# A change to a kernel

A Trainium2 kernel in raw Bass for eight cores. Each change is traced through the code before it is run; then its result is given, and at the end why.

## The inputs

From the reference program:

~~~python
D_MODEL = 1024
BATCH = 8
SEQ = 2048
DEPTH = 2
CHUNK = 64
Q_BLOCK = 128
N_A = DEPTH // 2
N_B = DEPTH - N_A
CONV_W = 3
N_HEADS = 8
QK_NOPE = 128
QK_ROPE = 64
V_HEAD = 128
Q_LORA = 384
KV_LORA = 256
D_FF = 2816
ROPE_THETA = 10000.0
EPS = 1e-6
NEG_INF = -1e30
MAX_POS_OFFSET = 8192
kernel_name = 'yoco_shortconv_mla_convffn'
def setup_inputs(seed: int = 0) -> dict:
    key = jax.random.key(seed)
    ks = jax.random.split(key, 32)
    f32 = jnp.float32
    resid = (2 * DEPTH) ** -0.5
    def w(k, shape, fan_in, extra=1.0):
        return jax.random.normal(k, shape, f32) * (fan_in ** -0.5) * extra
    def gain(k, shape):
        return 1.0 + 0.02 * jax.random.normal(k, shape, f32)
    x = jax.random.normal(ks[0], (BATCH, SEQ, D_MODEL), f32)
    offsets = jax.random.randint(ks[1], (BATCH, 1), 0, MAX_POS_OFFSET, dtype=jnp.int32)
    positions = offsets + jnp.arange(SEQ, dtype=jnp.int32)[None, :]
    return {
        'x': x,
        'positions': positions,
        'attn_norm': gain(ks[2], (DEPTH, D_MODEL)),
        'ffn_norm': gain(ks[3], (DEPTH, D_MODEL)),
        'final_norm': gain(ks[4], (D_MODEL,)),
        'sc_w_in': w(ks[5], (N_A, D_MODEL, 3 * D_MODEL), D_MODEL),
        'sc_conv_w': w(ks[6], (N_A, CONV_W, D_MODEL), CONV_W),
        'sc_w_out': w(ks[7], (N_A, D_MODEL, D_MODEL), D_MODEL, resid),
        'kv_in_norm': gain(ks[8], (D_MODEL,)),
        'w_dkv': w(ks[9], (D_MODEL, KV_LORA), D_MODEL),
        'kv_latent_norm': gain(ks[10], (KV_LORA,)),
        'w_kr': w(ks[11], (D_MODEL, QK_ROPE), D_MODEL),
        'w_uk': w(ks[12], (KV_LORA, N_HEADS * QK_NOPE), KV_LORA),
        'w_uv': w(ks[13], (KV_LORA, N_HEADS * V_HEAD), KV_LORA),
        'w_dq': w(ks[14], (N_B, D_MODEL, Q_LORA), D_MODEL),
        'q_latent_norm': gain(ks[15], (N_B, Q_LORA)),
        'w_uq': w(ks[16], (N_B, Q_LORA, N_HEADS * (QK_NOPE + QK_ROPE)), Q_LORA),
        'w_o': w(ks[17], (N_B, N_HEADS * V_HEAD, D_MODEL), N_HEADS * V_HEAD, resid),
        'ffn_w_up': w(ks[18], (DEPTH, D_MODEL, 2 * D_FF), D_MODEL),
        'ffn_conv_w': w(ks[19], (DEPTH, CONV_W, D_FF), CONV_W),
        'ffn_conv_b': 0.02 * jax.random.normal(ks[20], (DEPTH, D_FF), f32),
        'ffn_w_down': w(ks[21], (DEPTH, D_FF, D_MODEL), D_FF, resid),
    }
~~~

## The kernel

This version passes the check below. Parts that the changes do not touch are left out, as marked.

~~~python
import contextlib
import math
import numpy as np
import concourse.bass as bass
import concourse.mybir as mybir
from concourse.bass_utils import run_bass_kernel_spmd
F32 = mybir.dt.float32
BF16 = mybir.dt.bfloat16
I32 = mybir.dt.int32
ALU = mybir.AluOpType
AF = mybir.ActivationFunctionType
S = 2048
D = 1024
NTT = 4
TT = 512
DFF = 2816
NHC = 22
GRP = 4
NHEAD = 8
EPS = 1e-6
SCALE = 192.0 ** -0.5
TWO_PI = 2.0 * math.pi
PI_LIM = 3.1415925
K = 1024
VW = 130
HSLOT = 12 * K + 16 * VW * 2
C_ATTN = 0
C_FFN = 16
C_FINAL = 32
C_KVIN = 40
C_KVLAT = 48
C_QLAT = 50
C_SCW = 56
C_FCW = 80
C_FCB = 212
C_INVF = 256
C_SIGN = 257
C_BIAS = 258
C_NCOL = 264
GROUPS = [(g0, min(g0 + GRP, NHC)) for g0 in range(0, NHC, GRP)]
LASTG = len(GROUPS) - 1
class Signal:
    def __init__(self, sem, known):
        self.sem = sem
        self.known = known
        self.value = 0
        self.after = {}
    def up(self, event, by=1):
        self.value += by
        assert event not in self.after, event
        self.after[event] = self.value
        return self.sem, by
    def at(self, event):
        return self.sem, (0 if self.known is None else self.known[event])
class Engine:
    def __init__(self, q):
        self.q = q
        self.seen = {}
    def wait_ge(self, sem, value):
        if value > self.seen.get(sem.name, 0):
            self.q.wait_ge(sem, value)
            self.seen[sem.name] = value
class Banks:
    def __init__(self):
        self.bank = {}
        self.before = {}
        self.holder = {}
        self.rings = {}
    def ring(self, name, ids):
        self.rings[name] = [list(ids), 0]
    def resize(self, name, n):
        ids, i = self.rings[name]
        b = ids[(i - 1) % len(ids)] if i else -1
        self.rings[name] = [list(range(n)), (b + 1) % n if b < n else 0]
    def take(self, name, product):
        r = self.rings[name]
        b = r[0][r[1] % len(r[0])]
        r[1] += 1
        self.bank[product] = b
        self.before[product] = self.holder.get(b)
        self.holder[b] = product
def closing(nm, n):
    out = [[] for _ in range(n)]
    out[0] = [("sq", nm, 6, 2), ("sqm", nm, 4, 2)]
    out[1] = [("sqm", nm, 6, 2)]
    out[2] = [("fin", nm)]
    for c in range(8):
        out[3 + c * (n - 3) // 8].append(("sc", nm, c))
    return out
def plan():
# ... lines 91 to 95 left out
    def put(*some):
        for st in some:
            kind = st[0]
            if kind == "sqm":
                if st[2] == 0:
                    bk.take("mb" if st[1][0] in ("lq", "lk") else "nb", ("norm", st[1]))
            elif kind in ("unit", "oc", "up", "down", "lat", "kr", "krj"):
                bk.take("mb", st)
            elif kind in ("qx", "qn", "kn", "qp", "vh", "turn"):
                bk.take(ring["main"], st)
            elif kind == "score":
                bk.take("s", st)
            elif kind == "pv" and st[3] == 0:
                bk.take("o", ("o",) + st[1:3] + (0,))
                bk.take("o", ("o",) + st[1:3] + (1,))
            steps.append(st)
    def fill(lists, i):
        if i < len(lists):
            put(*lists[i])
    def squares(nm):
        return [("sq", nm, c, 2) for c in (0, 2, 4, 6)]
    def sums(nm):
        return [("sqm", nm, c, 2) for c in (0, 2, 4, 6)]
    def scales(nm):
        return [("sc", nm, c) for c in range(8)]
    def opened(nm):
        return [[("sq", nm, 6, 2), ("sqm", nm, 4, 2)], [("sqm", nm, 6, 2)], [("fin", nm)] + scales(nm)]
    def out_tiles(which, tt, nm, beside=()):
        for oc in range(8):
            put(("oc", which, oc, tt))
            fill(beside, oc)
            if oc in (3, 5, 7):
                put(("sq", nm, oc - 3, 2))
            if oc in (5, 7):
                put(("sqm", nm, oc - 5, 2))
    def unit(j, tt, beside=()):
        for gi in range(3):
            put(("unit", j, tt, gi))
            fill(beside, gi)
        put(("conv", j, tt))
    def beside_units(nm):
        q, m, sc = squares(nm), sums(nm), scales(nm)
        return [[q[0:1], q[1:2] + m[0:1], q[2:3] + m[1:2]], [q[3:4] + m[2:3], m[3:4], [("fin", nm)]],
                [sc[0:3], sc[3:6], sc[6:8]], []]
    def unit_by_chunks(j, tt, beside=()):
        for gi in range(3):
            bk.take("mb", ("unit", j, tt, gi))
        for i in range(4):
            put(("chunks", j, tt, i))
            fill(beside, i)
        put(("conv", j, tt))
    n0, n1 = ("n0", 0), ("n0", 1)
# ... lines 148 to 153 left out
    unit_by_chunks(2, 0, [[], [], [], squares(n1)])
    put(*sums(n1)[0:3])
    unit_by_chunks(3, 0, [[], sums(n1)[3:4] + [("fin", n1)] + scales(n1)])
    for tt in (1, 2):
        f = beside_units(("n0", tt + 1))
        for j in range(4):
            if (j, tt) == (0, 1):
                unit_by_chunks(j, tt, f[j])
            else:
                unit(j, tt, f[j])
    again = scales(("n0", 0))
    for j in range(4):
        unit(j, 3, [[], again[2 * j:2 * j + 1], again[2 * j + 1:2 * j + 2]])
        if j < 2:
            put(("win", j + 4))
    bk.resize("mb", 8)
    for j in range(4, 8):
        for tt in range(NTT):
# ... lines 172 to 175 left out
    def proj_stage(which, n):
        for tt in range(NTT):
            out_tiles(which, tt, (n, tt), closing((n, tt - 1), 8) if tt else ())
    def ffn(l, first, opening):
        fillers = []
        lag = []
        def up(j, tt, downs=()):
            put(("up", l, j, tt, 0))
            if opening:
                put(*opening.pop(0))
            put(("up", l, j, tt, 1))
            if opening:
                put(*opening.pop(0))
            put(("taps", l, j, tt))
            while lag:
                put(lag.pop(0))
            gate = ("gate", l, j, tt)
            if downs:
                put(*downs)
                put(gate)
            else:
                lag.append(gate)
            for _ in range(2):
                if fillers:
                    put(fillers.pop(0))
        put(("dn", l, 0), ("dn", l, 1))
        for gi in range(LASTG + 1):
            g0, g1 = GROUPS[gi]
            if l == 0 and gi in (0, 1, 2):
                put(("stage", gi))
            if l == 0 and gi == 3:
                fillers.extend(("rot", tt, i) for tt in range(NTT) for i in range(9))
            todo = [("down", l, gi - 1, tt, oc) for tt in range(NTT) for oc in range(8)] if 0 < gi < LASTG else []
            per = len(todo) // ((g1 - g0) * NTT)
            for j in range(g0, g1):
                for tt in range(NTT):
                    ds, todo = todo[:per], todo[per:]
                    if (j, tt) == (0, 0):
                        put(("edge", l))
                        up(0, 0)
                    else:
                        up(j, tt, ds)
                    if (j, tt) == (0, 1):
                        bk.resize("mb", 8)
                if j + 3 < NHC:
                    put(("wup", l, j + 3))
            if 0 < gi < LASTG:
                put(("dn", l, gi + 1))
        put(*fillers)
        put(*lag)
        bk.resize("mb", 6)
# ... lines 227 to 229 left out
    def kvq(tt, beside):
        for i, c in enumerate((2, 3, 4, 0, 1)):
            put(("lat", tt, c))
            fill(beside, i)
        put(("kr", tt), ("table", tt))
        fill(beside, 5)
        q, k = ("lq", tt), ("lk", tt)
        return [[("sq", q, 0, 2)], [("sq", q, 2, 1), ("sqm", q, 0, 2), ("krj", tt)],
                [("sq", k, 0, 2), ("sqm", q, 2, 1)], [("fin", q), ("sqm", k, 0, 2)],
                [("fin", k), ("sc", q, 0), ("sc", q, 1)], [("sc", q, 2), ("sc", k, 0), ("sc", k, 1)]]
# ... lines 240 to 243 left out
    lat = kvq(0, closing(("n2", 2), 6))
    out_tiles("down0", 3, ("n2", 3), lat)
    put(("wa", "uq", 0), ("wa", "qr", 0), ("wa", "uv"), ("wa", "uq", 1), ("wa", "qr", 1))
    lat = kvq(1, closing(("n2", 3), 6))
    lat = kvq(2, lat)
    lat = kvq(3, lat)
    def head_pieces(hd):
        pair, out = (hd + 1) // 2, []
        for tt in range(NTT):
            some = [(kind, hd, tt) for kind in ("qn", "kn", "vh")]
            if hd == 0:
                some = [("qx", 0, tt)] + some[:2] + [("qp", 0, tt)] + some[2:]
            elif pair < NHEAD // 2 and tt // 2 == (hd + 1) % 2:
                some = [("qx", pair, tt)] + some[:2] + [("qp", pair, tt)] + some[2:]
            out += some
        if hd + 2 < NHEAD:
            out.append(("wa", "uq", hd + 2))
        if hd in (0, 2):
            out.append(("wa", "qr", hd // 2 + 2))
        return out
    put(("blank", 0))
    for i, p in enumerate(head_pieces(0)):
        put(p)
        fill(lat, i)
    put(("blank", 1))
    blocks = [(hd, qt, kb) for hd in range(NHEAD) for qt in range(NTT) for kb in range(4 * qt + 4)]
    ring["main"] = "m7"
    look = 2
    pieces, turns = [], []
    for j in range(look):
        put(("score",) + blocks[j])
    for i, (hd, qt, kb) in enumerate(blocks):
        if qt == 0 and kb == 0:
            put(*pieces)
            pieces = head_pieces(hd + 1) if hd + 1 < NHEAD else []
            start, n_pieces = i, len(pieces)
            if hd == NHEAD - 1:
                put(*[("wo", oc) for oc in range(8)])
                put(*[("wup", 1, j) for j in range(3)])
        if i + look < len(blocks):
            if blocks[i + look][0] != hd:
                put(*pieces)
                pieces = []
            put(("score",) + blocks[i + look])
        if pieces and (i - start) * n_pieces >= (n_pieces - len(pieces)) * 37:
            put(pieces.pop(0))
        put(("pv", hd, qt, kb))
        if turns and i >= turns[0][0]:
            put(turns.pop(0)[1])
        if kb == 4 * qt + 1:
            put(("even", hd, qt, 0))
        elif kb == 4 * qt + 3:
            put(("even", hd, qt, 1))
            turns.append((i + 2, ("turn", hd, qt)))
    put(*[st for _, st in turns])
    proj_stage("w_o", "n3")
    ffn(1, False, opened(("n3", 3)))
    for tt in range(NTT):
# ... lines 302 to 304 left out
    for some in opened(("n4", 3)):
# ... lines 306 to 308 left out
def build_once(known):
    nc = bass.Bass("TRN2", target_bir_lowering=False)
    steps, bk = plan()
    def dram(name, shape, dt, kind="ExternalInput"):
        return nc.dram_tensor(name, shape, dt, kind=kind).ap()
    xT_d = dram("xT", [NTT, 128, 8 * TT], F32)
# ... lines 315 to 330 left out
    with contextlib.ExitStack() as stack:
        class Mem:
            def __init__(self, name, nbytes):
                h = stack.enter_context(nc.sbuf_tensor("sb_" + name, [128, nbytes // 2], BF16))
                self.view = {BF16: h[:, :], F32: h[:, :].bitcast(F32), I32: h[:, :].bitcast(I32)}
            def at(self, off, n, dt=BF16, p0=0, p1=128):
                sz = 2 if dt == BF16 else 4
                return self.view[dt][p0:p1, off // sz: off // sz + n]
        hbuf = Mem("h", 64 * K)
        A = Mem("A", 32 * K)
        B = Mem("B", 2 * HSLOT + 2 * VW)
# ... lines 342 to 346 left out
        E = Mem("E", 18 * K)
# ... lines 348 to 352 left out
        banks = [stack.enter_context(nc.psum_tensor("ps%d" % i, [128, TT], F32)) for i in range(8)]
        def signal(name):
            sig = Signal(stack.enter_context(nc.semaphore(name)), None if known is None else known[name])
            signals[name] = sig
            return sig
        signals = {}
        pe_done = signal("pe_done")
        act_done = signal("act_done")
        dve_done = signal("dve_done")
        pool_done = signal("pool_done")
        cst_in, cb_in, pos_in = signal("cst_in"), signal("cb_in"), signal("pos_in")
        x_in = [[signal("x%d_in_%d" % (t, i)) for i in range(4 if t < 2 else 1)] for t in range(NTT)]
        win_in = [signal("win_in_%d" % i) for i in range(2)]
        win_part = [[signal("win%d_part_%d" % (j, i)) for i in range(4)] for j in range(4)]
# ... lines 367 to 374 left out
        cos_moved = [signal("cos_moved_%d" % t) for t in range(NTT)]
        kr_moved = signal("kr_moved")
        wo_in = [signal("wo_in_%d" % i) for i in range(8)]
        out_done = signal("out_done")
        def ccol(i):
            return cst.at(4 * i, 1, F32)
        ccol_eps = ccol(C_NCOL - 1)
        ones = cb.at(0, 128)
        Jm = cb.at(256, 128)
        ident = cb.at(512, 128)
        swap = cb.at(768, 128)
        def bank(product, lo=0, hi=TT, p0=0, p1=128):
            return banks[bk.bank[product]][p0:p1, lo:hi]
        def H(c, tt, n=1):
            return hbuf.at((tt * 8 + c) * 2 * K, n * TT, F32)
        def As(c, tt):
            return A.at((tt * 8 + c) * K, TT)
        def Bs(r, tt):
            return B.at((r * 4 + tt) * K, TT)
        def win_slot(j):
            i = (0, 1, 2, 3, 0, 1, 0, 1)[j]
            return i, (W2.at(0, 3072), W2.at(6 * K, 3072), W3.at(0, 3072), W3.at(6 * K, 3072))[i]
        def panel(oc):
            return W4.at(oc * 2 * K, 1024)
        def up_slot(j):
            return W3.at((j % 3) * 4 * K, 2048)
        def dn_slot(gi):
            g0, g1 = GROUPS[gi]
            return W4.at((gi % 2) * 8 * K, (g1 - g0) * 1024).rearrange("p (j n) -> p j n", j=g1 - g0)
        def ab(j, tt):
            return Bs(((j // GRP) % 2) * 4 + j % GRP, tt)
        def T0(tt):
            return W2.at(tt * 2 * K, TT, F32)
# ... lines 408 to 415 left out
        def wuq_slot(hd):
            return W4.at(4 * K + (hd % 2) * 768, 384).rearrange("p (k n) -> p k n", k=3)
        def wqr_slot(pair):
            return W4.at(4 * K + 1536 + (pair % 2) * 768, 384).rearrange("p (k n) -> p k n", k=3)
        def sines(tt):
            return A.at((tt * 8 + 6) * K, TT, F32)
        def qcos(tt):
            return E.at((10 + 2 * (tt % 2)) * K, TT, F32)
        def qsin(tt):
            return E.at((16 + tt % 2) * K, TT)
        def qrope(pair, lo, n):
            return B.at((pair % 2) * HSLOT + 8 * K + 32 * VW + 2 * lo, n)
        def krope(hd, lo, n):
            return W1.at(2 * lo, n) if hd % 2 else W2.at(8 * K + 2 * lo, n)
        def ckv(c, tt):
            return Dg.at((c * 4 + tt) * K, TT)
        def cq(c, tt):
            return W3.at((c * 4 + tt) * K, TT)
        def kr(tt, p1=128):
            return W2.at(8 * K + tt * K, TT, BF16, 0, p1)
        def raw(tt, c, n=1):
            return (E.at(c * 2 * K, n * TT, F32), B.at(HSLOT + 2 * c * K, n * TT, F32))[tt % 2]
        def HB(hd, r, lo, n, p0=0, p1=128):
            return B.at((hd % 2) * HSLOT + r * 4 * K + 2 * lo, n, BF16, p0, p1)
        def values(hd):
            return B.at((hd % 2) * HSLOT + 8 * K, 16 * VW).rearrange("p (b n) -> p b n", b=16)
        def values_first(hd):
            at = (hd % 2) * HSLOT // 2 + 4 * K
            v = B.view[BF16]
            return bass.AP(v.tensor, v.offset + at, [list(v.ap[0]), [HSLOT - at, 2], [1, 129]])
        def flat_out(hd, qt, qb=0, n=4):
            return E.at(8 * K + ((hd * NTT + qt) % 2) * K + qb * 256, n * 128)
        def pt(i):
            return E.at(i * K, TT)
        def nsrc(nm, c, n=1):
            st, tt = nm
            return raw(tt, 2 + c, n) if st == "lq" else raw(tt, c, n) if st == "lk" else H(c, tt, n)
        def ndst(nm, c):
            st, tt = nm
            return cq(c, tt) if st == "lq" else ckv(c, tt) if st == "lk" else H(c, tt) if st == "n4" else As(c, tt)
        def ninv(nm):
            if nm == ("n0", 0):
                return E.at(8 * K, TT, F32)
            return {"lq": B.at(HSLOT + 11 * K, TT, F32), "lk": B.at(HSLOT + 13 * K, TT, F32)}.get(nm[0], rsb.at(0, TT, F32))
        rsq = E.at(10 * K, TT, F32)
        N_CHUNKS = {"lq": 3, "lk": 2}
        N_FEAT = {"lq": 384.0, "lk": 256.0}
        N_GAIN = {"n0": C_ATTN, "n1": C_FFN, "n2": None, "n3": C_FFN + 8, "n4": C_FINAL, "lq": C_QLAT, "lk": C_KVLAT}
        sq_no = {}
        for st in steps:
# ... lines 466 to 468 left out
        def sq_slot(st):
            return sq.at((sq_no[st] % 2) * 2 * K, st[3] * TT)
        def drained(product):
            on_act = act_done.known is not None and ("read", product) in act_done.known
            return (act_done if on_act else dve_done).at(("read", product))
        exp_no = {}
        for st in steps:
# ... lines 476 to 478 left out
        for st in exp_no:
# ... lines 480 to 484 left out
        def tensor(q):
            pe = Engine(q)
            def bank_free(product):
                if bk.before[product] is not None:
                    pe.wait_ge(*drained(bk.before[product]))
            for st in steps:
                kind = st[0]
                if kind == "sqm":
                    _, nm, c0, n = st
                    product = ("norm", nm)
                    if c0 == 0:
                        pe.wait_ge(*cb_in.at("cb"))
                        bank_free(product)
                    pe.wait_ge(*act_done.at(("sq",) + st[1:]))
                    for i in range(n):
                        ins = q.matmul(bank(product), ones, sq_slot(("sq",) + st[1:])[:, i * TT:(i + 1) * TT],
                                       start=(c0 + i == 0), stop=(c0 + i == N_CHUNKS.get(nm[0], 8) - 1))
                    ins.then_inc(*pe_done.up(st))
                elif kind == "unit":
# ... lines 504 to 506 left out
                    for i in range(4):
                        pe.wait_ge(*(win_part[j][i].at("w") if j < 4 else win_in[slot].at(j)))
                    bank_free(st)
                    for k in range(8):
                        pe.wait_ge(*dve_done.at(("sc", ("n0", tt), k)))
                        ins = q.matmul(bank(st), wv[:, k, (1, 2, 0)[gi], :], As(k, tt), start=(k == 0), stop=(k == 7))
                    ins.then_inc(*pe_done.up(st))
                elif kind == "chunks":
                    _, j, tt, i = st
                    wv = win_slot(j)[1].rearrange("p (k t n) -> p k t n", k=8, t=3)
                    pe.wait_ge(*win_part[j][i].at("w"))
                    for k in (2 * i, 2 * i + 1):
                        pe.wait_ge(*dve_done.at(("raw", k) if tt == 0 else ("sc", ("n0", tt), k)))
                        for gi in range(3):
                            if k == 0:
# ... lines 522 to 526 left out
                elif kind == "oc" and st[1] in ("w_out", "w_o"):
# ... lines 528 to 534 left out
                    for k in range(8):
                        if which == "w_out":
                            src = Bs(k, tt)
                            pe.wait_ge(*dve_done.at(("z", k, tt)))
                        else:
                            src = As(k, tt)
                            pe.wait_ge(*dve_done.at(("read", ("turn", k, tt))))
                        ins = q.matmul(bank(st), wv[:, k, :], src, start=(k == 0), stop=(k == 7))
                    ins.then_inc(*pe_done.up(st))
                elif kind == "up":
# ... lines 545 to 548 left out
                    for k in range(8):
                        pe.wait_ge(*dve_done.at(("sc", (("n1", "n3")[l], tt), k)))
                        ins = q.matmul(bank(st), wv[:, k, half, :], As(k, tt), start=(k == 0), stop=(k == 7))
                    ins.then_inc(*pe_done.up(st))
# ... lines 553 to 638 left out
                elif kind == "pv":
                    _, hd, qt, kb = st
                    c0 = max(0, 128 * (kb - 4 * qt))
                    pe.wait_ge(*dve_done.at(("read", ("vh", hd, kb // 4))))
                    pe.wait_ge(*act_done.at(st))
                    for qb in range(c0 // 128, 4):
                        o = ("o", hd, qt, qb // 2)
# ... lines 646 to 651 left out
                        else:
                            ins = q.matmul(bank(o, lo, lo + 129), p, values(hd)[:, kb, 0:129], start=False,
                                           stop=(qb % 2 == 1 and kb == 4 * qt + qb))
                    ins.then_inc(*pe_done.up(st))
                elif kind == "turn":
                    _, hd, qt = st
                    bank_free(st)
                    for qb in range(4):
                        pe.wait_ge(*dve_done.at(("read", ("o", hd, qt, qb // 2))))
                        ins = q.matmul(bank(st, qb * 128, (qb + 1) * 128), flat_out(hd, qt, qb, 1), ident,
                                       start=True, stop=True)
                    ins.then_inc(*pe_done.up(st))
        def scalar(q):
            act = Engine(q)
            for st in steps:
                kind = st[0]
                if kind == "sq":
# ... lines 669 to 671 left out
                    for c in range(c0, c0 + n):
                        if nm[0] == "n0":
                            act.wait_ge(*x_in[nm[1]][c // 2 if nm[1] < 2 else 0].at("x"))
                        elif nm[0] == "lq":
                            act.wait_ge(*act_done.at(("read", ("lat", nm[1], 2 + c))))
# ... lines 677 to 747 left out
        for st in steps:
# ... lines 749 to 753 left out
        for st in steps:
# ... lines 755 to 761 left out
        def vector(q):
# ... lines 763 to 766 left out
            def add_to_h(product, oc, tt):
                dve.wait_ge(*pe_done.at(product))
                if ("h", oc, tt) in dve_done.after:
                    dve.wait_ge(dve_done.sem, dve_done.after[("h", oc, tt)])
                q.tensor_tensor(out=H(oc, tt), in0=bank(product), in1=H(oc, tt), op=ALU.add).then_inc(
                    *dve_done.up(("read", product)))
                dve_done.after[("h", oc, tt)] = dve_done.value
            def evict(product, dst, p1=128):
                dve.wait_ge(*pe_done.at(product))
                q.tensor_copy(out=dst, in_=bank(product, 0, TT, 0, p1)).then_inc(*dve_done.up(("read", product)))
            for st in steps:
                kind = st[0]
                if kind == "raw":
                    c = st[1]
                    dve.wait_ge(*x_in[0][c // 2].at("x"))
                    q.tensor_scalar(out=As(c, 0), in0=H(c, 0), scalar1=ccol(C_ATTN + c), scalar2=None,
                                    op0=ALU.mult).then_inc(*dve_done.up(st))
                elif kind == "sc":
                    _, nm, c = st
                    dve.wait_ge(*act_done.at(("fin", nm)))
                    if nm == ("n0", 0):
                        dve.wait_ge(*pe_done.at(("unit", 3, 0, 2)))
                    col = N_GAIN[nm[0]]
                    if col is None:
                        q.tensor_tensor(out=ndst(nm, c), in0=nsrc(nm, c), in1=ninv(nm), op=ALU.mult).then_inc(
                            *dve_done.up(st))
                    else:
                        q.scalar_tensor_tensor(out=ndst(nm, c), in0=nsrc(nm, c), scalar=ccol(col + c), in1=ninv(nm),
                                               op0=ALU.mult, op1=ALU.mult).then_inc(*dve_done.up(st))
                elif kind == "conv":
                    _, j, tt = st
# ... lines 798 to 831 left out
                        q.tensor_tensor(out=y, in0=y, in1=ninv(("n0", 0)), op=ALU.mult).then_inc(
                            *dve_done.up(("y normed", j)))
# ... lines 834 to 904 left out
                elif kind == "kr":
                    dve.wait_ge(*pe_done.at(st))
                    dve.wait_ge(*act_done.at(("sin", st[1])))
                    q.tensor_tensor(out=RTk, in0=bank(st), in1=T0(st[1]), op=ALU.mult).then_inc(
                        *dve_done.up(("read", st)))
                elif kind == "krj":
                    evict(st, kr(st[1], 64), 64)
                elif kind == "blank":
                    q.memset(values(st[1])[:, :, 128:129], 1.0).then_inc(*dve_done.up(st + ("ones",)))
                    if st[1] == 0:
                        q.memset(B.at(2 * HSLOT, VW), 0.0).then_inc(*dve_done.up("zero block"))
                        dve.wait_ge(*dve_done.at(("sc", ("lk", 2), 1)))
                        for d in range(4):
                            q.memset(E.at((3 + d) * K + 256 * d, 64, BF16, 64, 128), 0.0).then_inc(
                                *dve_done.up(("zero p", d)))
                elif kind == "qx":
                    _, pair, tt = st
                    if pair or tt >= 2:
                        dve.wait_ge(*dve_done.at(("read", ("qp", pair, tt - 2) if tt >= 2 else ("qp", pair - 1, tt + 2))))
                    dve.wait_ge(*pe_done.at(st))
                    dve.wait_ge(*cos_moved[tt].at("cos"))
# ... lines 926 to 933 left out
                elif kind == "qp":
                    _, pair, tt = st
                    dve.wait_ge(*pe_done.at(st))
                    dve.wait_ge(*dve_done.at(("cos part", pair, tt)))
                    q.tensor_tensor(out=qrope(pair, tt * TT, TT), in0=bank(st), in1=qcos(tt), op=ALU.add).then_inc(
                        *dve_done.up(("read", st)))
                elif kind == "vh":
# ... lines 941 to 943 left out
                elif kind == "even":
                    _, hd, qt, half = st
                    o = ("o", hd, qt, half)
                    n = hd * NTT + qt
                    inv = hal.at(((2 * n + half) % 4) * 8, 2, F32)
                    if n >= 2:
                        dve.wait_ge(*pe_done.at(("turn", (n - 2) // NTT, (n - 2) % NTT)))
                    dve.wait_ge(*pe_done.at(("pv", hd, qt, 4 * qt + 2 * half + 1)))
                    q.reciprocal(out=inv, in_=bank(o, 128, 258)[:, ::129]).then_inc(*dve_done.up(("inv", hd, qt, half)))
                    dve.wait_ge(*dve_done.at(("inv", hd, qt, half)))
                    for i in range(2):
                        ins = q.tensor_scalar(out=flat_out(hd, qt, 2 * half + i, 1),
                                              in0=bank(o, i * 129, i * 129 + 128), scalar1=inv[:, i:i + 1],
                                              scalar2=None, op0=ALU.mult)
                    ins.then_inc(*dve_done.up(("read", o)))
                elif kind == "turn":
                    if st[1] >= 6:
                        dve.wait_ge(*dve_done.at(("read", ("qx", 3, 3))))
                    evict(st, As(*st[1:]))
        def gpsimd(q):
            pool = Engine(q)
            def fold(name, dst, off, ncol, gcol):
                for k in range(8):
                    q.tensor_scalar(out=dst[:, k, :], in0=W2.at(off + k * ncol * 4, ncol, F32), scalar1=ccol(gcol + k),
                                    scalar2=None, op0=ALU.mult).then_inc(*pool_done.up(("fold", name, k)))
            def load_win(j):
                slot, w = win_slot(j)
                q.dma_start(out=w, in_=win_d[j], max_dma_last_dim=4096).then_inc(*win_in[slot].up(j, 16))
            def load_parts(j):
                for i in range(4):
                    q.dma_start(out=win_slot(j)[1][:, i * 768:(i + 1) * 768], in_=win_d[j, :, i * 768:(i + 1) * 768],
                                max_dma_last_dim=4096).then_inc(*win_part[j][i].up("w", 16))
                    if (j, i) == (0, 1):
                        q.dma_start(out=cb.at(0, 512), in_=cb_d[:, :], max_dma_last_dim=4096).then_inc(
                            *cb_in.up("cb", 16))
            load_parts(0)
            pool.wait_ge(*x_in[0][2].at("x"))
            load_parts(1)
            load_parts(2)
            pool.wait_ge(*x_in[1][2].at("x"))
            load_parts(3)
            pool.wait_ge(*x_in[3][0].at("x"))
            q.dma_start(out=W4.at(0, 8 * K).rearrange("p (o n) -> p o n", o=8), in_=wout_d.rearrange("o p n -> p o n"),
                        max_dma_last_dim=4096).then_inc(*wout_in.up("w_out", 16))
            for st in steps:
                kind = st[0]
                if kind == "win":
                    j = st[1]
                    pool.wait_ge(*pe_done.at(("unit", {4: 0, 5: 1, 6: 4, 7: 5}[j], 3, 2)))
                    load_win(j)
                elif kind == "wup":
                    _, l, j = st
                    if j >= 3:
                        pool.wait_ge(*pe_done.at(("up", l, j - 3, 3, 1)))
                    elif l == 0:
                        pool.wait_ge(*pe_done.at(("unit", 3, 3, 2)))
                    else:
                        pool.wait_ge(*pe_done.at(("qn", NHEAD - 1, 3)))
                    q.dma_start(out=up_slot(j), in_=wup_d[l, j], max_dma_last_dim=4096).then_inc(
                        *wup_in[j % 3].up((l, j), 16))
                elif kind == "dn":
                    _, l, gi = st
                    g0, g1 = GROUPS[gi]
                    if gi >= 2:
                        pool.wait_ge(*pe_done.at(("down", l, gi - 2, 3, 7)))
                    else:
                        pool.wait_ge(*pe_done.at(("oc", ("w_out", "w_o")[l], 7, 3)))
                    q.dma_start(out=dn_slot(gi), in_=wdn_d[l, g0:g1].rearrange("j p n -> p j n"),
                                max_dma_last_dim=4096).then_inc(*dn_in[gi % 2].up((l, gi), 16))
                elif kind == "stage" and st[1] == 1:
                    pool.wait_ge(*cst_in.at("cst"))
                    pool.wait_ge(*kvst_in[0].at("w"))
                    fold("dkv", wdkv, 0, 256, C_KVIN)
                    pool.wait_ge(*kvst_in[1].at("w"))
                    fold("kr", wkr, 8 * K, 128, C_KVIN)
                elif kind == "stage" and st[1] == 2:
                    pool.wait_ge(*kvst_in[2].at("w"))
                    fold("dq", wdq, 0, 384, C_ATTN + 8)
                elif kind == "wa":
                    if st[1] == "uk":
                        pool.wait_ge(*pe_done.at(("down", 0, 3, 3, 7)))
                        q.dma_start(out=wuk, in_=wuk_d[:, :], max_dma_last_dim=4096).then_inc(*wuk_in.up("w_uk", 16))
                    elif st[1] == "uv":
                        pool.wait_ge(*pe_done.at(("oc", "down0", 7, 3)))
# ... lines 1028 to 1040 left out
                elif kind == "krj" and st[1] == 3:
                    pool.wait_ge(*pe_done.at(("lat", 3, 1)))
                    q.memset(W1.at(0, S, BF16, 0, 64), 0.0).then_inc(*pool_done.up("zero odd kr"))
                elif kind == "wo":
                    oc = st[1]
                    pool.wait_ge(*pe_done.at(("vh", NHEAD - 1, 3)))
                    q.dma_start(out=panel(oc), in_=wo_d[oc], max_dma_last_dim=4096).then_inc(*wo_in[oc].up("w_o", 16))
        def sync(q):
            sp = Engine(q)
            q.dma_start(out=cst.at(0, C_NCOL, F32), in_=cst_d[:, :]).then_inc(*cst_in.up("cst", 16))
            for i in range(4):
                q.dma_start(out=H(2 * i, 0, 2), in_=xT_d[0, :, i * 1024:(i + 1) * 1024]).then_inc(
                    *x_in[0][i].up("x", 16))
            sp.wait_ge(*win_part[2][2].at("w"))
            for i in range(4):
                q.dma_start(out=H(2 * i, 1, 2), in_=xT_d[1, :, i * 1024:(i + 1) * 1024]).then_inc(
                    *x_in[1][i].up("x", 16))
            sp.wait_ge(*win_part[3][2].at("w"))
            for tt in (2, 3):
                q.dma_start(out=H(0, tt, 8), in_=xT_d[tt]).then_inc(*x_in[tt][0].up("x", 16))
            for st in steps:
                kind = st[0]
                if kind == "stage" and st[1] == 0:
                    sp.wait_ge(*pe_done.at(("unit", 7, 3, 2)))
                    q.dma_start(out=W2.at(0, 2048, F32), in_=wdkv_d[:, :]).then_inc(*kvst_in[0].up("w", 16))
                    q.dma_start(out=W2.at(8 * K, 1024, F32), in_=wkr_d[:, :]).then_inc(*kvst_in[1].up("w", 16))
                elif kind == "stage" and st[1] == 1:
                    sp.wait_ge(*pool_done.at(("fold", "kr", 7)))
                    q.dma_start(out=W2.at(0, 3072, F32), in_=wdq_d[:, :]).then_inc(*kvst_in[2].up("w", 16))
                elif kind == "rot" and st[2] == 0:
# ... lines 1071 to 1075 left out
                elif kind == "table":
                    tt = st[1]
                    sp.wait_ge(*dve_done.at(("read", ("kr", tt))))
                    for lo, of in ((0, 96), (32, 64), (64, 96), (96, 64)):
                        q.dma_start(out=sines(tt)[lo:lo + 32, :], in_=T0(tt)[of:of + 32, :]).then_inc(
                            *sin_moved[tt].up(lo, 16))
                    sp.wait_ge(*sin_moved[tt].at(96))
                    q.dma_start(out=T0(tt)[64:128, :], in_=T0(tt)[0:64, :]).then_inc(*cos_moved[tt].up("cos", 16))
                elif kind == "krj" and st[1] == 3:
                    sp.wait_ge(*pe_done.at(("lat", 3, 1)))
                    sp.wait_ge(*dve_done.at(("read", st)))
                    q.dma_start(out=W1.at(0, S, BF16, 64, 128), in_=W2.at(8 * K, S, BF16, 0, 64)).then_inc(
                        *kr_moved.up("kr", 16))
                elif kind == "store":
                    tt = st[1]
                    sp.wait_ge(*dve_done.at(("sc", ("n4", tt), 7)))
                    q.dma_start(out=out_d[tt], in_=H(0, tt, 8)).then_inc(*out_done.up(tt, 16))
                elif kind == "last store":
                    for c in (1, 3, 5, 7):
                        sp.wait_ge(*dve_done.at(("sc", ("n4", 3), c)))
                        q.dma_start(out=out_d[3, :, (c - 1) * TT:(c + 1) * TT], in_=H(c - 1, 3, 2)).then_inc(
                            *out_done.up((3, c), 16))
                    sp.wait_ge(*out_done.at((3, 7)))
        with nc.Block() as block:
            block.tensor(tensor)
# ... lines 1101 to 1105 left out
def build():
    _, known = build_once(None)
    nc, again = build_once(known)
    assert again == known
    return nc
def _kchunk(w):
    K, N = w.shape
    return np.ascontiguousarray(w.reshape(K // 128, 128, N).transpose(1, 0, 2))
# ... lines 1114 to 1117 left out
    def put(col, vec):
        n = vec.shape[0] // 128
        cst[:, col:col + n] = vec.reshape(n, 128).T
# ... lines 1121 to 1133 left out
    half = 32
# ... lines 1135 to 1151 left out
    def panels(w):
        t = _kchunk(w).reshape(128, 8, 8, 128).transpose(2, 0, 1, 3)
        return np.ascontiguousarray(t).reshape(8, 128, 8 * 128)
# ... lines 1155 to 1172 left out
def _prep_core(inp, b):
    x = inp["x"][b]
    xT = np.ascontiguousarray(x.T.reshape(8, 128, NTT, TT).transpose(2, 1, 0, 3)).reshape(NTT, 128, 8 * TT)
    pos = np.ascontiguousarray(np.broadcast_to(inp["positions"][b].astype(np.int32)[None, :], (128, S)))
    return {"xT": xT, "pos": pos}
_NC_CACHE = []
# ... lines 1179 to 1195 left out
def kernel(**inputs):
    out, _ = run(inputs)
    return out
~~~

## The check

Each version is built for the chip and then run in the instruction-level simulator with its race detector on. The run must end, and the outputs must be finite and agree with the reference within bounds. A version can fail by a data race, a semaphore race, a deadlock, NaN or inf, wrong values, a read of memory that it has not written, or a refusal by the build. The simulator fills memory that was never written with NaN and refuses most reads of bytes that still belong to an earlier tile.

## Change 1, to the kernel above

~~~diff
--- before.py
+++ after.py
@@ -101,7 +101,7 @@
                     bk.take("mb" if st[1][0] in ("lq", "lk") else "nb", ("norm", st[1]))
             elif kind in ("unit", "oc", "up", "down", "lat", "kr", "krj"):
                 bk.take("mb", st)
-            elif kind in ("qx", "qn", "kn", "qp", "vh", "turn"):
+            elif kind in ("qx", "qn", "kn", "qp", "vh"):
                 bk.take(ring["main"], st)
             elif kind == "score":
                 bk.take("s", st)
@@ -135,6 +135,9 @@
         put(("conv", j, tt))
     def beside_units(nm):
         q, m, sc = squares(nm), sums(nm), scales(nm)
+        if nm == ("n0", 2):
+            return [[], [q[0:1], q[1:2] + m[0:1], q[2:3] + m[1:2]],
+                    [q[3:4] + m[2:3], m[3:4], [("fin", nm)] + sc[0:2]], [sc[2:4], sc[4:6], sc[6:8]]]
         return [[q[0:1], q[1:2] + m[0:1], q[2:3] + m[1:2]], [q[3:4] + m[2:3], m[3:4], [("fin", nm)]],
                 [sc[0:3], sc[3:6], sc[6:8]], []]
     def unit_by_chunks(j, tt, beside=()):
@@ -154,6 +157,7 @@
     unit_by_chunks(2, 0, [[], [], [], squares(n1)])
     put(*sums(n1)[0:3])
     unit_by_chunks(3, 0, [[], sums(n1)[3:4] + [("fin", n1)] + scales(n1)])
+    put(*[("again", c) for c in range(8)])
     for tt in (1, 2):
         f = beside_units(("n0", tt + 1))
         for j in range(4):
@@ -161,9 +165,8 @@
                 unit_by_chunks(j, tt, f[j])
             else:
                 unit(j, tt, f[j])
-    again = scales(("n0", 0))
     for j in range(4):
-        unit(j, 3, [[], again[2 * j:2 * j + 1], again[2 * j + 1:2 * j + 2]])
+        unit(j, 3)
         if j < 2:
             put(("win", j + 4))
     bk.resize("mb", 8)
@@ -251,32 +254,40 @@
         pair, out = (hd + 1) // 2, []
         for tt in range(NTT):
             some = [(kind, hd, tt) for kind in ("qn", "kn", "vh")]
-            if hd == 0:
-                some = [("qx", 0, tt)] + some[:2] + [("qp", 0, tt)] + some[2:]
-            elif pair < NHEAD // 2 and tt // 2 == (hd + 1) % 2:
+            if pair < NHEAD // 2 and tt // 2 == (hd + 1) % 2:
                 some = [("qx", pair, tt)] + some[:2] + [("qp", pair, tt)] + some[2:]
             out += some
+        if hd == 1:
+            out.sort(key=lambda p: p[0] in ("qx", "qp"))
         if hd + 2 < NHEAD:
             out.append(("wa", "uq", hd + 2))
         if hd in (0, 2):
             out.append(("wa", "qr", hd // 2 + 2))
         return out
+    def first_pieces(tt):
+        return [(kind, 0, tt) for kind in ("qx", "qn", "kn", "qp", "vh")]
     put(("blank", 0))
-    for i, p in enumerate(head_pieces(0)):
+    for i, p in enumerate(first_pieces(0)):
         put(p)
         fill(lat, i)
+    put(*lat[5])
     put(("blank", 1))
+    first = {}
+    for tt, slots in ((1, (0, 0, 1, 1, 4)), (2, (6, 7, 13, 8, 15)), (3, (17, 18, 25, 20, 27))):
+        for i, p in zip(slots, first_pieces(tt)):
+            first.setdefault(i, []).append(p)
+    first[28] = [("wa", "uq", 2), ("wa", "qr", 2)]
     blocks = [(hd, qt, kb) for hd in range(NHEAD) for qt in range(NTT) for kb in range(4 * qt + 4)]
     ring["main"] = "m7"
     look = 2
-    pieces, turns = [], []
+    pieces = []
     for j in range(look):
         put(("score",) + blocks[j])
     for i, (hd, qt, kb) in enumerate(blocks):
         if qt == 0 and kb == 0:
             put(*pieces)
             pieces = head_pieces(hd + 1) if hd + 1 < NHEAD else []
-            start, n_pieces = i, len(pieces)
+            start, n_pieces = i if hd else 9, len(pieces)
             if hd == NHEAD - 1:
                 put(*[("wo", oc) for oc in range(8)])
                 put(*[("wup", 1, j) for j in range(3)])
@@ -285,17 +296,16 @@
                 put(*pieces)
                 pieces = []
             put(("score",) + blocks[i + look])
-        if pieces and (i - start) * n_pieces >= (n_pieces - len(pieces)) * 37:
+        if hd == 0:
+            put(*first.get(i, ()))
+        if pieces and (i - start) * n_pieces >= (n_pieces - len(pieces)) * (37 if hd else 28):
             put(pieces.pop(0))
         put(("pv", hd, qt, kb))
-        if turns and i >= turns[0][0]:
-            put(turns.pop(0)[1])
         if kb == 4 * qt + 1:
             put(("even", hd, qt, 0))
         elif kb == 4 * qt + 3:
             put(("even", hd, qt, 1))
-            turns.append((i + 2, ("turn", hd, qt)))
-    put(*[st for _, st in turns])
+            put(("turn", hd, qt))
     proj_stage("w_o", "n3")
     ffn(1, False, opened(("n3", 3)))
     for tt in range(NTT):
@@ -375,6 +385,7 @@
         cos_moved = [signal("cos_moved_%d" % t) for t in range(NTT)]
         kr_moved = signal("kr_moved")
         wo_in = [signal("wo_in_%d" % i) for i in range(8)]
+        turned = [signal("turned_%d" % i) for i in range(NTT)]
         out_done = signal("out_done")
         def ccol(i):
             return cst.at(4 * i, 1, F32)
@@ -444,7 +455,7 @@
             v = B.view[BF16]
             return bass.AP(v.tensor, v.offset + at, [list(v.ap[0]), [HSLOT - at, 2], [1, 129]])
         def flat_out(hd, qt, qb=0, n=4):
-            return E.at(8 * K + ((hd * NTT + qt) % 2) * K + qb * 256, n * 128)
+            return E.at((8, 9, 14, 15)[qt] * K + qb * 256, n * 128)
         def pt(i):
             return E.at(i * K, TT)
         def nsrc(nm, c, n=1):
@@ -508,7 +519,7 @@
                         pe.wait_ge(*(win_part[j][i].at("w") if j < 4 else win_in[slot].at(j)))
                     bank_free(st)
                     for k in range(8):
-                        pe.wait_ge(*dve_done.at(("sc", ("n0", tt), k)))
+                        pe.wait_ge(*(dve_done.at(("sc", ("n0", tt), k)) if tt else pool_done.at(("again", k))))
                         ins = q.matmul(bank(st), wv[:, k, (1, 2, 0)[gi], :], As(k, tt), start=(k == 0), stop=(k == 7))
                     ins.then_inc(*pe_done.up(st))
                 elif kind == "chunks":
@@ -538,7 +549,7 @@
                             pe.wait_ge(*dve_done.at(("z", k, tt)))
                         else:
                             src = As(k, tt)
-                            pe.wait_ge(*dve_done.at(("read", ("turn", k, tt))))
+                            pe.wait_ge(*turned[tt].at((k, tt)))
                         ins = q.matmul(bank(st), wv[:, k, :], src, start=(k == 0), stop=(k == 7))
                     ins.then_inc(*pe_done.up(st))
                 elif kind == "up":
@@ -652,14 +663,6 @@
                         else:
                             ins = q.matmul(bank(o, lo, lo + 129), p, values(hd)[:, kb, 0:129], start=False,
                                            stop=(qb % 2 == 1 and kb == 4 * qt + qb))
-                    ins.then_inc(*pe_done.up(st))
-                elif kind == "turn":
-                    _, hd, qt = st
-                    bank_free(st)
-                    for qb in range(4):
-                        pe.wait_ge(*dve_done.at(("read", ("o", hd, qt, qb // 2))))
-                        ins = q.matmul(bank(st, qb * 128, (qb + 1) * 128), flat_out(hd, qt, qb, 1), ident,
-                                       start=True, stop=True)
                     ins.then_inc(*pe_done.up(st))
         def scalar(q):
             act = Engine(q)
@@ -784,8 +787,6 @@
                 elif kind == "sc":
                     _, nm, c = st
                     dve.wait_ge(*act_done.at(("fin", nm)))
-                    if nm == ("n0", 0):
-                        dve.wait_ge(*pe_done.at(("unit", 3, 0, 2)))
                     col = N_GAIN[nm[0]]
                     if col is None:
                         q.tensor_tensor(out=ndst(nm, c), in0=nsrc(nm, c), in1=ninv(nm), op=ALU.mult).then_inc(
@@ -910,6 +911,8 @@
                 elif kind == "krj":
                     evict(st, kr(st[1], 64), 64)
                 elif kind == "blank":
+                    if st[1]:
+                        dve.wait_ge(*dve_done.at(("sc", ("lk", 3), 1)))
                     q.memset(values(st[1])[:, :, 128:129], 1.0).then_inc(*dve_done.up(st + ("ones",)))
                     if st[1] == 0:
                         q.memset(B.at(2 * HSLOT, VW), 0.0).then_inc(*dve_done.up("zero block"))
@@ -946,8 +949,8 @@
                     o = ("o", hd, qt, half)
                     n = hd * NTT + qt
                     inv = hal.at(((2 * n + half) % 4) * 8, 2, F32)
-                    if n >= 2:
-                        dve.wait_ge(*pe_done.at(("turn", (n - 2) // NTT, (n - 2) % NTT)))
+                    if hd:
+                        dve.wait_ge(*turned[qt].at((hd - 1, qt)))
                     dve.wait_ge(*pe_done.at(("pv", hd, qt, 4 * qt + 2 * half + 1)))
                     q.reciprocal(out=inv, in_=bank(o, 128, 258)[:, ::129]).then_inc(*dve_done.up(("inv", hd, qt, half)))
                     dve.wait_ge(*dve_done.at(("inv", hd, qt, half)))
@@ -956,10 +959,6 @@
                                               in0=bank(o, i * 129, i * 129 + 128), scalar1=inv[:, i:i + 1],
                                               scalar2=None, op0=ALU.mult)
                     ins.then_inc(*dve_done.up(("read", o)))
-                elif kind == "turn":
-                    if st[1] >= 6:
-                        dve.wait_ge(*dve_done.at(("read", ("qx", 3, 3))))
-                    evict(st, As(*st[1:]))
         def gpsimd(q):
             pool = Engine(q)
             def fold(name, dst, off, ncol, gcol):
@@ -977,12 +976,14 @@
                         q.dma_start(out=cb.at(0, 512), in_=cb_d[:, :], max_dma_last_dim=4096).then_inc(
                             *cb_in.up("cb", 16))
             load_parts(0)
-            pool.wait_ge(*x_in[0][2].at("x"))
             load_parts(1)
             load_parts(2)
-            pool.wait_ge(*x_in[1][2].at("x"))
+            for i in range(4):
+                q.dma_start(out=H(2 * i, 1, 2), in_=xT_d[1, :, i * 1024:(i + 1) * 1024],
+                            max_dma_last_dim=4096).then_inc(*x_in[1][i].up("x", 16))
             load_parts(3)
-            pool.wait_ge(*x_in[3][0].at("x"))
+            for tt in (2, 3):
+                q.dma_start(out=H(0, tt, 8), in_=xT_d[tt], max_dma_last_dim=4096).then_inc(*x_in[tt][0].up("x", 16))
             q.dma_start(out=W4.at(0, 8 * K).rearrange("p (o n) -> p o n", o=8), in_=wout_d.rearrange("o p n -> p o n"),
                         max_dma_last_dim=4096).then_inc(*wout_in.up("w_out", 16))
             for st in steps:
@@ -1010,6 +1011,12 @@
                         pool.wait_ge(*pe_done.at(("oc", ("w_out", "w_o")[l], 7, 3)))
                     q.dma_start(out=dn_slot(gi), in_=wdn_d[l, g0:g1].rearrange("j p n -> p j n"),
                                 max_dma_last_dim=4096).then_inc(*dn_in[gi % 2].up((l, gi), 16))
+                elif kind == "again":
+                    c = st[1]
+                    pool.wait_ge(*act_done.at(("fin", ("n0", 0))))
+                    pool.wait_ge(*pe_done.at(("unit", 3, 0, 2)))
+                    q.scalar_tensor_tensor(out=As(c, 0), in0=H(c, 0), scalar=ccol(C_ATTN + c), in1=ninv(("n0", 0)),
+                                           op0=ALU.mult, op1=ALU.mult).then_inc(*pool_done.up(st))
                 elif kind == "stage" and st[1] == 1:
                     pool.wait_ge(*cst_in.at("cst"))
                     pool.wait_ge(*kvst_in[0].at("w"))
@@ -1051,13 +1058,6 @@
             for i in range(4):
                 q.dma_start(out=H(2 * i, 0, 2), in_=xT_d[0, :, i * 1024:(i + 1) * 1024]).then_inc(
                     *x_in[0][i].up("x", 16))
-            sp.wait_ge(*win_part[2][2].at("w"))
-            for i in range(4):
-                q.dma_start(out=H(2 * i, 1, 2), in_=xT_d[1, :, i * 1024:(i + 1) * 1024]).then_inc(
-                    *x_in[1][i].up("x", 16))
-            sp.wait_ge(*win_part[3][2].at("w"))
-            for tt in (2, 3):
-                q.dma_start(out=H(0, tt, 8), in_=xT_d[tt]).then_inc(*x_in[tt][0].up("x", 16))
             for st in steps:
                 kind = st[0]
                 if kind == "stage" and st[1] == 0:
@@ -1086,6 +1086,14 @@
                     sp.wait_ge(*dve_done.at(("read", st)))
                     q.dma_start(out=W1.at(0, S, BF16, 64, 128), in_=W2.at(8 * K, S, BF16, 0, 64)).then_inc(
                         *kr_moved.up("kr", 16))
+                elif kind == "turn":
+                    _, hd, qt = st
+                    for half in range(2):
+                        sp.wait_ge(*dve_done.at(("read", ("o", hd, qt, half))))
+                    if hd >= 6:
+                        sp.wait_ge(*dve_done.at(("read", ("qx", 3, 3))))
+                    q.dma_start_transpose(out=As(hd, qt).rearrange("p (b n) -> p b n", b=4),
+                                          in_=flat_out(hd, qt)).then_inc(*turned[qt].up((hd, qt), 16))
                 elif kind == "store":
                     tt = st[1]
                     sp.wait_ge(*dve_done.at(("sc", ("n4", tt), 7)))
~~~

### Trace

1. The hunks in order.
 - `put`: "turn" no longer takes a bank of `ring["main"]`.
 - `beside_units`: a separate spread for ("n0", 2).
 - Eight ("again", c) steps come after `unit_by_chunks(3, 0, ...)`; the late scales of ("n0", 0) go.
 - `head_pieces`: no head-0 case, and head 1 is sorted. `first_pieces` and the `first` table spread head 0 over its own blocks, on ring "m7".
 - The turn step follows `even(.., 1)`; head 0 paces its pieces from block 9 over 28.
 - `turned[4]` semaphores are new; `flat_out` moves to E at 8, 9, 14 and 15 K.
 - PE: units of tt 0 wait on Pool; `w_o` waits on `turned`; the turn matmuls go.
 - DVE: the ("n0", 0) wait goes, blank 1 gains a wait, `even` waits on `turned`, and the turn evict goes.
 - Pool: x tiles 1 to 3 load here, and `again` computes As(c, 0). SP loses those loads and gains the DMA transposes.

2. The `again` steps. Pool writes As(c,0) after `act_done.at(("fin", ("n0", 0)))` and `pe_done.at(("unit", 3, 0, 2))`. Could an earlier chunk matmul still read As(c,0)? Matmuls complete in program order per the Trainium skill's TensorE page, so unit (3,0,2) covers j = 0 to 3. The operands are H in fp32 (SBUF), a [128,1] gain column and ninv at E 8K, 2 KiB; none lies in PSUM, which GpSimd could not touch. The op is elementwise, each core on its own partitions. The gain column has landed: the unit that Pool waits for used the DVE `raw` results, which read the same columns.

3. Readers of the new As(c,0). Units with tt = 0 exist only for j = 4 to 7, since j < 4 goes by chunks. They wait `pool_done.at(("again", k))` for k = 0..7. Can H(c,0) be overwritten before Pool reads it? `add_to_h` waits `pe_done.at(product)` of an oc matmul that follows those units on PE, so no. The next printed user of E 8K is raw(0,4), later still. Chunks at tt = 0 wait on ("raw", k), so no printed wait names the vanished ("sc", ("n0",0), k).

4. `beside_units(("n0",2))`. It is used at tt = 1: j=0 gets nothing, j=1 three squares and two sums, j=2 the last square, the last two sums, fin and sc 0–1, j=3 sc 2–7. All eight scales precede the units of tt 2 in the plan. The sum over chunks 0,2,4,6 still follows each square in order.

5. Loads. x_in[1][0..3] and x_in[2], x_in[3] each still receive one 16, now from Pool. The removed waits only throttled traffic; the targets H(.,1..3) are fresh buffers. `cb_in` is still issued within `load_parts(0)`. Pool waits on nothing before these loads, so no cycle starts here.

6. Head 0 spread. Head 0 blocks: qt0 is 0–3, qt1 4–11, qt2 12–23, qt3 24–39. The score of block i+2 is put at trip i, before `first`.
 - tt 1: qx, qn at 0, kn, qp at 1; score 4 is put at 2, and kb 4 (block 8) at 6. vh at 4 precedes pv of block 8.
 - tt 2: qx 6, qn 7, qp 8 precede score 12 at trip 10; kn 13 precedes score 20 at 18; vh 15 precedes pv 20.
 - tt 3: qx 17, qn 18, qp 20 precede score 24 at 22; kn 25 precedes score 36 at 34; vh 27 precedes pv 36.
 The score's own waits are left out. The pv wait is per kb//4: `("vh", hd, kb // 4)`. Data order holds in the plan.

7. Buffers of qx. qx(0,2) waits qp(0,0), qx(0,3) waits qp(0,1), qx(1,0) waits qp(0,2), put at 8. Head 1 has 12 + 4 + 1 = 17 pieces; its sorted qx begins at piece 12, trip 29, since 20·17 = 340 ≥ 336. qx(1,1) needs qp(0,3), put at 20, so no circular wait. ("wa","uq",2) and ("wa","qr",2) at 28 come after qn(0,3) and qp(0,3); the last head-1 piece pops at 36, before head 1's scores force a flush at 38.

8. Bank m7. qx(0,1) and kn(0,1) may take the same bank in turn. Each `before` is an earlier step drained by an evict that is earlier in the plan too, so PE waits forward on nothing. Removed turns leave no holder, as `take` is never called for them.

9. Early scores against leftovers of the latents. Can exp into E 0..7K hit raw(2)? The sc of ("lk",2) is filled beside `kvq(3)`, before `first_pieces(0)`; qp(0,0), which the first scores consume, is a later DVE step. The zero blocks of pt are memset by DVE before vh(0,0), on which pv waits. For B slot 1: values(1) lies at HSLOT+8K to about 12K, over raw(3,4) and ninv. `put(*lat[5])` now comes before blank 1, and `dve_done.at(("sc", ("lk", 3), 1))` is awaited. The order in lat[5] is lq chunk 2, then lk 0, 1, so that wait covers both reads.

10. flat_out. The E bytes at 8, 9, 14, 15 K stand beside pt 0–7K, qcos 10–14K and qsin 16–18K: disjoint. `even(hd,qt)` for hd > 0 waits `turned[qt].at((hd-1, qt))`, so the DMA has read the slot. At hd 0 the earlier raw(2,4) was consumed by DVE steps ahead of the read of vh(0,0), for which the `pv` that `even` awaits has waited.

11. The reciprocal slot. hal slot (2n+half)%4 recurs at n+2, and at hd 0 no turn wait remains. Does anything still order the old reads against the rewrite? The pv of n=2 waits for its o bank. The ring's size is left out; with three o banks, the holder is ("o", 0, 0, 1) or ("o", 0, 1, 0), no earlier than ("o", 0, 0, half). Its read is incremented after both tensor_scalars, and the new `even` waits for that pv.

12. Semaphores `turned`. turned[qt] gets 16 per head. turn(hd,qt) is issued after the reads of o(hd,qt), which follow the wait for head hd−1. So two DMAs never share it in flight, which avoids the mix the Trainium skill's DMA page describes. PE waits 16, 32, .. 128 in order of k.

13. The transpose. It is issued from SP only, bf16, SBUF destination, 128 partitions, offsets multiples of 1 K: it meets the constraints on the DMA page. Only one stream transposes. The removed matmul gave out[v, qb·128+q] = flat[q, qb·128+v]; the [p, b, n] view with b = 4 is that same layout if the builder maps 128-column blocks to b. The printed lines do not show that mapping.

14. Target As(hd,qt). For hd < 6 the old lat reads precede attention on PE. For hd 6, 7 the sines share A; SP waits `("read", ("qx", 3, 3))`. That piece belongs to head 6 and is issued during head 5, so no deadlock. `w_o` reads wait on `turned`, and the writes of sc n3 follow `w_o`.

15. Weighing. No fault met. The riskiest new access is the DMA transpose into As(hd, qt), closed by `pe.wait_ge(*turned[tt].at((k, tt)))` for its reader and by the `turned` wait in `even` for its source. Remaining doubt is the builder's handling of the transposed view, the Pool `scalar_tensor_tensor`, and the unseen score waits. The forecast is a pass.

Verdict before the run: it passes the check (chance of passing: 77 in 100).

### Result

The version was refused by the build.

~~~text
ValueError: I-11405: Engine Pool is invalid for TensorScalarPtr instruction. Must be DVE. A scalar_tensor_tensor runs only on the Vector engine (DVE), and the compiler refuses the program. Use nc.vector.scalar_tensor_tensor
  line 1190, in run: _NC_CACHE.append(build())
  line 1115, in build: _, known = build_once(None)
  line 1111, in build_once: block.gpsimd(gpsimd)
  line 1018, in gpsimd: q.scalar_tensor_tensor(out=As(c, 0), in0=H(c, 0), scalar=ccol(C_ATTN + c), in1=ninv(("n0", 0)),
~~~

## Trying a fix

The build refuses an instruction before anything runs: I-11405 says that engine Pool is invalid for TensorScalarPtr and that `scalar_tensor_tensor` runs only on DVE. Line 1018 of its trace is in `gpsimd`, in the new `again` branch, where change 1 moved the DVE scaling of `("n0", 0)` to Pool with its opcode. The message concerns the first such step; all eight use that call. A repair that stays on Pool has to leave `H * gain * ninv` in `As(c, 0)` with an opcode Pool can build. The `raw` step already put `H(c, 0) * ccol(C_ATTN + c)` there, and the chunk matmuls of j = 3, tt = 0 still read that value before `again`. Only the factor `ninv(("n0", 0))` is missing, so one in-place `tensor_tensor` suffices. Splitting into a `tensor_scalar` and a `tensor_tensor` would need a Pool wait between them. No other printed Pool line has this slip.

~~~diff
--- before.py
+++ after.py
@@ -1016,6 +1016,6 @@
                     pool.wait_ge(*act_done.at(("fin", ("n0", 0))))
                     pool.wait_ge(*pe_done.at(("unit", 3, 0, 2)))
-                    q.scalar_tensor_tensor(out=As(c, 0), in0=H(c, 0), scalar=ccol(C_ATTN + c), in1=ninv(("n0", 0)),
-                                           op0=ALU.mult, op1=ALU.mult).then_inc(*pool_done.up(st))
+                    q.tensor_tensor(out=As(c, 0), in0=As(c, 0), in1=ninv(("n0", 0)), op=ALU.mult).then_inc(
+                        *pool_done.up(st))
                 elif kind == "stage" and st[1] == 1:
                     pool.wait_ge(*cst_in.at("cst"))
~~~

The refused opcode disappears, while the eight increments of `pool_done` and both Pool waits stay. The PE wait covers the last reads of `As(c, 0)`, and the DVE `raw` writes through the matmuls that waited for them. The product is rounded to bf16 once more, which should be small against the bounds. The build stopped in `gpsimd`, so a second fault may hide in the transposing DMA of `sync` or in the new order of head 0. A pass is somewhat likelier than not. Chance of passing: 68 in 100.

The patched version passed the check.

The run confirms that `tensor_tensor` builds on Pool with these operands, and that its values stay within the bounds; the patched version was not run on a chip. The patch cures the fault and keeps the `again` steps on Pool. It gives up the fresh product from fp32 `H(c, 0)`: the stored bf16 value is scaled and rounded again. That a split would need a Pool wait was not tested.

## Why change 1 failed

A `scalar_tensor_tensor` runs only on the Vector engine; the rule comes from the builder's message. Buffers, dtypes and waits play no part in the refusal: the pairing of engine and instruction is enough. Before the change the "sc" branch of `vector(q)` issued this scaling on DVE, which protected it.

The trace in hindsight. Step 2 went wrong. It cleared the new Pool call with "none lies in PSUM, which GpSimd could not touch. The op is elementwise, each core on its own partitions." That checks memory and partitions and assumes that Pool accepts the opcode. Step 15 named "the Pool `scalar_tensor_tensor`" as a remaining doubt, yet ranked the transpose as riskiest and forecast a pass.

The printed code gave a warning sign, though not the rule: every `scalar_tensor_tensor` printed before the change is in `vector(q)`, while the scaling in the printed part of `gpsimd(q)`, `fold`, uses `q.tensor_scalar` with a gain column and no second tensor. That contrast called for the engine to be checked first.

Step 9 states as fact that qp(0,0) is what "the first scores consume", with the score code left out; that part is likely at best. Its claim that the memsets precede vh(0,0), on which `pv` waits, stands on the order of the plan and the printed wait on `("vh", hd, kb // 4)`. The transpose doubted in step 13 stands unchanged in the patched version, which passed, so it is no second fault under this check.

To carry over. When a change moves an instruction to another engine, check first that this engine has the instruction, before its operands and waits; `scalar_tensor_tensor` builds only on the Vector engine.
